# A change to a kernel

A Trainium2 kernel in raw Bass. Each change is traced through the code before it is run; then its result is given, and at the end why.

## The inputs

From the reference program:

~~~python
D_MODEL = 1024
BATCH = 1
SEQ = 256
DEPTH = 2
CHUNK = 64
HEAD_DIM = 64
SWA_HEADS = 8
SWA_KV_HEADS = 2
SWA_GROUP = SWA_HEADS // SWA_KV_HEADS
SWA_WINDOW = 128
SWA_WIN_CHUNKS = (SWA_WINDOW + CHUNK - 1) // CHUNK
RWKV_HEADS = 4
RWKV_W_RANK = 64
RWKV_A_RANK = 64
RWKV_G_RANK = 128
RWKV_GN_EPS = 64e-5
FOX_HEADS = 4
FOX_BLOCK = 128
DSA_HEADS = 4
IDX_HEADS = 4
IDX_DIM = 64
DSA_TOPK_MAX = 256
DSA_BLOCK = 128
D_FF = 2816
N_EXPERTS = 8
TOP_K = 2
D_FF_EXPERT = 1408
N_DENSE = (DEPTH + 1) // 2
N_MOE = DEPTH // 2
N_BRANCHES = 4
DN_ALPHA = (2 * DEPTH) ** 0.25
DN_BETA = (8 * DEPTH) ** -0.25
LN_EPS = 1e-5
ATTN_SCALE = HEAD_DIM ** -0.5
IDX_SCALE = IDX_DIM ** -0.5
IDX_W_SCALE = IDX_HEADS ** -0.5
SWA_Q = SWA_HEADS * HEAD_DIM
SWA_KV = SWA_KV_HEADS * HEAD_DIM
RWKV_W = RWKV_HEADS * HEAD_DIM
FOX_W = FOX_HEADS * HEAD_DIM
DSA_W = DSA_HEADS * HEAD_DIM
MIX_WIDTHS = (SWA_Q, RWKV_W, FOX_W, DSA_W)
MIX_WIDTH = SWA_Q + RWKV_W + FOX_W + DSA_W
D_IN = sum(IN_GROUPS)
def setup_inputs(seed=0):
    out = dict(first_inputs(seed))
    for name, value in second_inputs(seed + 1).items():
        if name != "x":
            out[name + "_2"] = value
    return out
def setup_inputs(seed=0):
    import zlib
    import numpy as np
    out = dict(_drawn_inputs(seed))
    spreads = {}
    factors = {'swa_sinks': 8.0,
     'rwkv_w_up': 8.0,
     'rwkv_a0': 7.995,
     'rwkv_k_k': 8.0,
     'rwkv_k_a': 3.975,
     'rwkv_gn_g': 4.98,
     'rwkv_gn_b': 7.933,
     'gate_bias': 3.769,
     'router_b': 4.769,
     'b_mod_2': 2.89,
     'norm_mix_2': 8.0,
     'moba_q_norm_2': 8.0,
     'moba_k_norm_2': 8.0,
     'moba_out_norm_2': 8.0,
     'diff_q_norm_2': 8.0,
     'diff_k_norm_2': 8.0,
     'diff_lambda_2': 4.545,
     'diff_subln_2': 8.0,
     'norm_ffn_2': 7.114}
    for name, (base, spread) in spreads.items():
        noise = np.random.default_rng([zlib.crc32(name.encode()), seed]).standard_normal(out[name].shape)
        drawn = base * np.exp(spread * noise) if base else spread * noise
        out[name] = __import__('jax').numpy.asarray(drawn.astype(out[name].dtype))
    for name, factor in factors.items():
        out[name] = (out[name] * factor).astype(out[name].dtype)
    return out
~~~

## The kernel

This version passes the check below. Parts that the changes do not touch are left out, as marked.

~~~python
from contextlib import ExitStack, contextmanager
import math
import numpy as np
import concourse.bass as bass
from concourse import mybir
F32 = mybir.dt.float32
U32 = mybir.dt.uint32
I32 = mybir.dt.int32
ALU = mybir.AluOpType
ACT = mybir.ActivationFunctionType
AX = mybir.AxisListType.X
P = 128
D = 1024
KT = D // P
SEQ = 256
NT = SEQ // P
DEPTH = 2
HD = 64
# ... lines 19 to 69 left out
class Signals:
# ... lines 71 to 79 left out
    def made(self, kind, *key, by=1):
        self.count[kind] = self.count.get(kind, 0) + by
        self.value[(kind, key)] = (self.count[kind], self.turn is not None)
        return self.sem(kind), by
    def also(self, kind, *key):
        self.value[(kind, key)] = (self.count[kind], self.turn is not None)
    def credit(self, kind):
        return self.known.per_turn[kind] if self.known and kind in CREDITED else 0
    def ready(self, kind, *key, back=0):
        value, looped = self.known.value[(kind, key)] if self.known else (1, False)
        if looped:
            step = self.known.per_turn[kind]
            return self.sem(kind), self.turn * step + (value + self.credit(kind) - back * step)
        return self.sem(kind), value
    @contextmanager
    def turns(self, eng, n, inner=None):
        before = dict(self.count)
        with eng.Fori(0, n) as turn:
            if inner is None:
                self.turn = turn
                yield turn
            else:
                with eng.Fori(0, inner) as place:
                    self.turn = turn * inner + place
                    yield place
# ... lines 105 to 108 left out
def build(nc, a, out, known):
    with ExitStack() as ctx:
        S = Signals(nc, ctx, known)
        made, ready = S.made, S.ready
# ... lines 113 to 116 left out
        xT = sb("xT", [P, KT, SEQ])
# ... lines 118 to 140 left out
        modcol = sb("modcol", [P, DEPTH, 48])
# ... lines 142 to 145 left out
        psum = ctx.enter_context(nc.psum_tensor("psum", [P, 8, 512], F32))
        top = [0]
        def view(*shape, parts=P, at=None):
            n = int(np.prod(shape))
            o = top[0] if at is None else at
            if at is None:
# ... lines 152 to 167 left out
        mix = view(8, SEQ)
# ... lines 169 to 206 left out
        number, before = view(WIDE), view(P)
# ... lines 208 to 219 left out
        x_slots = ([ring[:, (i + BEFORE_MOE) % SLOTS, :] for i in range(SLOTS)] + [oT[:, 0:8, :].rearrange("p a b -> p (a b)"),
                                                            xT[:].rearrange("p a b -> p (a b)")] + x_slots)
# ... lines 222 to 285 left out
        def unit_list(segment):
            kind, l = segment
            if kind == "in":
                w = kview(a["w_in"][l])
                for i in RWKV_IN + FILL_IN:
                    c = units1[i]
                    if c is None:
                        yield ("in", l, i), [(0, 64, w[:, :, IN_DSA + 256:IN_DSA + 320]),
# ... lines 294 to 297 left out
                    else:
                        yield ("in", l, i), [(0, 256, w[:, :, c:c + 256])]
            elif kind == "gate":
                w = kview(a["w_in"][l])
                for cp in range(4):
                    for b in range(4):
                        c = IN_GATE + b * D + cp * 256
                        yield ("gate", l, cp, b), [(0, 256, w[:, :, c:c + 256])]
            elif kind in ("out", "out2"):
                w = kview(a["w_out" if kind == "out" else "w_out_2"][l])
                for k in range(4):
                    yield (kind, l, k), [(None, D, w[:, 2 * k:2 * k + 2, :])]
            elif kind == "in2":
                w = kview(a["w_in_2"][l])
                for i in ORDER2:
                    yield ("in2", l, i), [(0, 256, w[:, :, UNIT * i:UNIT * i + 256])]
        def dense_units(name, w1, w3, w2):
            for s in range(FFN_STEPS):
                yield (name, "w1", s), [(0, UNIT_FF, kview(w1)[:, :, s * UNIT_FF:(s + 1) * UNIT_FF])]
                yield (name, "w3", s), [(0, UNIT_FF, kview(w3)[:, :, s * UNIT_FF:(s + 1) * UNIT_FF])]
                yield (name, "w2", s), [(None, D, kview(w2)[:, 2 * s:2 * s + 2, :])]
        def expert_units():
            ks = [a[n][0].rearrange("e (k p) c -> p e k c", p=P) for n in ("exp_w1", "exp_w3")]
            fs = a["exp_w2"][0].rearrange("e (f p) d -> p e f d", p=P)
            for q in range(SETS):
                es_ = slice(SET * q, SET * q + SET)
                for c in range(BLOCKS - 1):
                    for w, src in zip(("w1", "w3"), ks):
                        for kp in range(KT // 2):
                            yield (w, q, c, kp), [(2, 0, 256, src[:, es_, 2 * kp:2 * kp + 2, 256 * c:256 * c + 256])]
                for kp in range(KT // 2):
                    yield ("w13", q, kp), [(2, P * i, P, src[:, es_, 2 * kp:2 * kp + 2, FF - P:FF])
                                           for i, src in enumerate(ks)]
                for d in range(2):
                    for j in range(FT):
                        yield ("w2", q, d, j), [(1, 0, 512, fs[:, es_, j, 512 * d:512 * d + 512])]
# ... lines 334 to 377 left out
        def _(sp):
            take = slot_of()
            order = []
            def load_tokens(t):
                sp.dma_start(x[:, t, :], a["x"][0, t * P:(t + 1) * P, :]).then_inc(*made("x_in%d" % t, by=16))
            def load(unit, parts):
                slot = take()
                if len(order) >= SLOTS:
                    sp.wait_ge(*ready("pe_job", "unit", *order[-SLOTS][0]))
                for c0, n, src in parts:
                    k = src.shape[1]
                    if c0 is None:
                        dst = ring[:, slot, 0:k * D].rearrange("p (k c) -> p k c", k=k)
                    else:
                        dst = ring[:, slot, :].rearrange("p (k c) -> p k c", k=KT)[:, :, c0:c0 + n]
                    sp.dma_start(dst, src).then_inc(*made("slot%d" % slot, "unit", *unit, by=16))
                order.append((unit, 0))
            load_tokens(0)
            for seg, l in segments:
# ... lines 397 to 399 left out
                elif seg == "moe":
                    def load_expert_unit(u):
                        slot = x_slots[u % X_SLOTS]
                        for n, c0, w, src in x_units[u][1]:
                            dst = slot.rearrange("p (e k c) -> p e k c", e=SET, k=n)
                            for x_ in range(SET):
                                sp.dma_start(dst[:, x_, :, c0:c0 + w] if n > 1 else dst[:, x_, 0, c0:c0 + w],
                                             src[:, x_]).then_inc(S.sem("x_slot%d" % (u % X_SLOTS)), 16)
                    assert len(order) == BEFORE_MOE
                    for u in range(AHEAD):
                        sp.wait_ge(*ready("pe_job", "unit", *order[u - SLOTS][0]))
# ... lines 411 to 425 left out
                    del order[:]
# ... lines 427 to 436 left out
        def _(pool):
            barrier = barrier_of(pool)
            def step(ins, *key):
                ins.then_inc(*made("pool", *key))
                pool.wait_ge(S.sem("pool"), S.count["pool"])
# ... lines 442 to 492 left out
            def spread_rows(l):
                pool.wait_ge(*ready("dve", "mod_ready", l))
                for i in range(2):
                    col = 16 + 24 * i
                    step(pool.tensor_tensor(g_diag[:, i], ident[:].unsqueeze(1).broadcast_to([P, KT, P]),
                                            modcol[:, l, col:col + KT].unsqueeze(2).broadcast_to([P, KT, P]),
# ... lines 499 to 547 left out
        def _(act):
            barrier = barrier_of(act)
            def step(ins, *key):
                ins.then_inc(*made("act", *key))
            def two(v):
                return v.rearrange("p (a b) -> p a b", a=2)
            def dma(dst, src):
                act.dma_start(dst, src).then_inc(*made("param", by=16))
            def load_rows(l, g, b, *key):
                for i, r in enumerate((g, b)):
                    act.dma_start(rows[:, i, :], r.rearrange("(o d) -> o d", o=1).broadcast_to([P, D]))\
                        .then_inc(*made("rows", *key, by=16))
            def keep_mod_rows(l):
                act.wait_ge(*ready("pe_job", "mod_rows", l))
                step(act.copy(mod_rows[0:97, 0:4, :].rearrange("p c f -> p (c f)"),
                              psum[0:97, 0:2, :].rearrange("p b f -> p (b f)")), "mod_kept", l)
                step(act.copy(mod_rows[0:97, 4:6, :].rearrange("p c f -> p (c f)"), psum[0:97, 3, :]), "mod_kept", l)
                act.wait_ge(*ready("act", "mod_kept", l))
                for g in range(4):
# ... lines 567 to 576 stand in the diff
                for s in range(1, FFN_STEPS):
                    act.wait_ge(*ready("pe_job", "P1", *key, s))
                    if s >= 2:
                        act.wait_ge(*ready("dve", "C11", *key, s - 1))
                    step(act.copy(part[:], psum[:, FIRST_BANK, 0:UNIT_FF]), "P1", *key, s)
                    act.wait_ge(*ready("dve", "C21", *key, s))
                    step(act.activation(hh[:, 0:2, :], hh[:, 0:2, :], ACT.Silu), "silu", *key, s)
            def experts():
                act.wait_ge(*ready("dve", "rounds"))
                n_rounds = act.value_load(rounds_i[0:1, 0:1], min_val=1, max_val=3)
                def xstep(ins, *key):
                    ins.then_inc(*made("x_act", *key))
                def keep_tokens(q):
                    for k in range(0, KT, 2):
                        act.wait_ge(*ready("x_pe", "gather", q, k))
# ... lines 592 to 637 left out
            def fill(l, n, banks):
                for _ in range(n):
# ... lines 640 to 643 left out
                    if j >= len(FILL_IN):
                        cp, b = gate_place(j - len(FILL_IN))
                        for i in range(2):
                            c = 2 * cp + i
                            step(act.activation(zb[:, b, c, :], bank[:, i * 256:i * 256 + 256],
                                                ACT.Identity, bias=prm(l, "gate_b", b * KT + c)), "filled", l, j)
# ... lines 650 to 670 left out
            def norm_root(t, *key):
                act.wait_ge(*ready("dve", "var", *key, t))
                step(act.activation(sd[:, t:t + 1], mv[:, t, 1:2], ACT.Sqrt, bias=eps[:, 0:1]), "sd", *key, t)
            def exps(l, i, u):
                b = i % 2
                act.wait_ge(*ready("dve", "nm", l, u))
                for qt, (k0, nk) in enumerate(KEYS):
                    for h in range(2):
                        s = Sm[:, i % 4, h, k0:k0 + nk]
                        step(act.activation(s, s, ACT.Exp, bias=nm[:, b, qt, h:h + 1],
# ... lines 681 to 697 left out
            def load_params():
# ... lines 699 to 702 left out
                with nc.allow_non_contiguous_dma(reason="a few vectors of at most 1024 numbers"):
                    for l in range(DEPTH):
                        for name, n in PARAMS:
# ... lines 706 to 715 left out
                            c0 = poff[name][0]
                            dst = par_rows[c0:c0 + n, l, :]
# ... lines 718 to 729 left out
            for l in range(DEPTH):
                if l == 0:
                    transposed(("b1", l), 0)
                    transposed(("b1", l), 1)
# ... lines 734 to 745 left out
                act.wait_ge(*ready("dve", "mix", l))
                step(act.activation(tanh_w[0:64, :], mix[0:64, 6, :], ACT.Tanh), "tanh", l)
                step(act.activation(mix[:, 7, :], mix[:, 7, :], ACT.Sigmoid), "sig_g", l)
                act.wait_ge(*ready("pe_job", "w_up", l))
                for ct in range(2):
                    step(act.activation(sw[:, ct, :], psum[:, 0, ct * 256:ct * 256 + 256], ACT.Sigmoid,
                                        bias=prm(l, "w0", ct)), "sw", l)
                act.wait_ge(*ready("pe_job", "a_up", l))
                for ct in range(2):
                    step(act.activation(av[:, ct, :], psum[:, 1, ct * 256:ct * 256 + 256], ACT.Sigmoid,
                                        bias=prm(l, "a0", ct)), "a", l)
# ... lines 757 to 760 left out
                step(act.activation(sq[:], psum[:, 3, :].rearrange("p (a b) -> p a b", a=2), ACT.Sqrt,
                                    bias=eps[:, 3:4]), "kk_norm", l)
# ... lines 763 to 794 left out
                step(act.activation(sq[:], psum[:, 5, :].rearrange("p (a b) -> p a b", a=2), ACT.Sqrt,
                                    bias=eps[:, 1:2], scale=1.0 / HD), "gn", l)
# ... lines 797 to 803 left out
                step(act.activation(fox_t[0:4, 1, :], fox_t[0:4, 1, :], ACT.Ln, bias=1.0), "fox_ln", l)
# ... lines 805 to 819 left out
                transposed(("f1", l), 0)
# ... lines 821 to 823 left out
                transposed(("f1", l), 1)
# ... lines 825 to 831 left out
                if l == 0:
                    warm_roots("ln2", l)
                    norm_root(0, "ln2", l)
                    transposed(("b1", 1), 0)
                    norm_root(1, "ln2", l)
                    act.wait_ge(*ready("dve", "ln", "ln2", l, NT - 1))
                    transposed(("b1", 1), 1)
            def row_sum(which, l, t):
                act.wait_ge(*(ready("dve", "res", l, t) if which == "ffn" else ready("dve", "ln", "ln2", 1, t) if l == 0
                              else ready("dve", "acc", "ffn2", 0, t)))
                step(act.activation(xs[:, t, :], x[:, t, :], ACT.Square, accum_out=ss16[:, t:t + 1]),
                     "ms", which, l, t)
                act.wait_ge(*ready("act", "ms", which, l, t))
                step(act.activation(sd[:, t:t + 1], ss16[:, t:t + 1], ACT.Sqrt, bias=eps[:, 2:3],
                                    scale=1.0 / D), "rms", which, l, t)
# ... lines 847 to 857 stand in the diff
                    step(act.copy(grow[:, i, :], psum[:, 4 + 2 * i:6 + 2 * i, :].rearrange("p b f -> p (b f)")),
                         "grow", l, i)
            def square_heads(l, n):
                i = ORDER2[n]
                act.wait_ge(*ready("pe_job", "in2", l, i))
                q = QK.index(i)
                if q >= 2:
                    act.wait_ge(*ready("dve", "headsum", l, QK[q - 2]))
                step(act.activation(tsq[:, q % 2, :], psum[:, n % 2, :], ACT.Square, scale=HD ** -0.5), "sq", l, i)
            def head_roots(l, n):
                i = ORDER2[n]
                b = QK.index(i) % 2
                act.wait_ge(*ready("dve", "headsum", l, i))
                step(act.activation(ri8[:, b], ss8[:, b], ACT.Ln, bias=eps[:, 2:3]), "headlog", l, i)
                act.wait_ge(*ready("act", "headlog", l, i))
# ... lines 873 to 886 left out
            def exp2(l, p):
# ... lines 888 to 890 left out
                for qt, (k0, nk) in enumerate(KEYS):
                    for h in range(2):
                        s = Sm2[:, p % 4, h, k0:k0 + nk]
                        step(act.activation(s, s, ACT.Exp, bias=nm[:, p % 2, qt, h:h + 1],
# ... lines 895 to 917 left out
            for l in range(DEPTH):
                if l == 0:
                    warm_roots("ln2", 1)
                    norm_root(0, "ln2", 1)
                    row_sum("mix", l, 0)
                    norm_root(1, "ln2", 1)
                    modulate("mix", l, 0)
                    row_sum("mix", l, 1)
                else:
                    warm_roots("mix", l)
                    row_sum("mix", l, 0)
                    modulate("mix", l, 0)
                    row_sum("mix", l, 1)
                modulate("mix", l, 1)
# ... lines 932 to 1005 left out
                warm_roots("ffn", l)
                row_sum("ffn", l, 0)
                modulate("ffn", l, 0)
                row_sum("ffn", l, 1)
                modulate("ffn", l, 1)
                feed_forward("ffn2", l)
        @block.tensor
        def _(pe):
            barrier = barrier_of(pe)
            take = slot_of()
            def job(ins, *key):
                ins.then_inc(*made("pe_job", *key))
            def unit(*key):
                slot = take()
                pe.wait_ge(*ready("slot%d" % slot, "unit", *key))
                return ring[:, slot, :]
            def used(*key):
                S.also("pe_job", "unit", *key)
            def turn(src, tag, t, made_by=None):
                if made_by is not None:
                    pe.wait_ge(*ready("dve", *made_by, t))
# ... lines 1027 to 1044 stand in the diff
                    dst = psum[:, (0, 0, 1, 1, 3, 3)[c], (c % 2) * 256:(c % 2) * 256 + 256]
                    for g in range(4):
                        ins = pe.matmul(dst[32 * g:32 * g + 1, :], ones[:, 0:1], pmod[:, 6 * g + c, :],
                                        start=True, stop=True)
                job(ins, "mod_rows", l)
            def turn_mod(l, bank):
                pe.wait_ge(*ready("mod_turned", l))
                ins = pe.transpose(psum[:, bank, 0:48], mod_turned[0:48, :], ident[0:48, 0:48])
                job(ins, "mod_columns", l)
            def spread(l):
                pe.wait_ge(*ready("pool", "g_diag", l))
                if l == 0:
                    pe.wait_ge(*ready("dve", "var", "ln2", 1, 0))
                    pe.wait_ge(*ready("act", "warm", "ln2", 1))
                for i in range(2):
# ... lines 1060 to 1064 left out
            def fill(l, n, banks):
                for _ in range(n):
# ... lines 1067 to 1073 left out
                    if key == ("in", l, 9):
                        for t in range(NT):
                            ins = token_tile(psum[:, bank, t * 256:t * 256 + 256], w, 0, 256, t)
                    elif key in (("in", l, 2), ("in", l, 11)):
                        n_tok = P if key[2] == 2 else HD + 8
                        channel_tile(psum[:, bank, 0:256], w, 0, P)
                        for t in range(NT):
                            ins = token_tile(psum[:, bank, 256 + t * n_tok:256 + (t + 1) * n_tok], w, P, n_tok, t)
                    else:
                        for i in range(2):
                            ins = channel_tile(psum[:, bank, i * 256:i * 256 + 256], w, i * P, P)
                    job(ins, "fill", l, j)
                    used(*key)
                    fill_in[bank] = j
            filled, fill_in = [0], {}
            def channel_tile(dst, w, c0, m, act_t=xT):
                for k in range(KT):
# ... lines 1091 to 1099 stand in the diff
                pe.wait_ge(*ready("dve", "g", *key, s))
                for f in range(2):
                    for t in tiles:
                        for h in range(2):
                            ins = pe.matmul(psum[:, 4 + 2 * t + h, :],
                                            gT[:, s % 2, f * 256 + t * P:f * 256 + t * P + P],
                                            w2[:, f * D + h * 512:f * D + h * 512 + 512],
                                            start=(s == 0 and f == 0), stop=(s == FFN_STEPS - 1 and f == 1))
                return ins
            def downed(ins, key, s):
                job(ins, "down", *key, s)
                used(key, "w2", s)
            def product(bank, half, weights, tokens):
                for f in range(2):
                    dst = psum[:, bank, half * 256 + f * P:half * 256 + f * P + P]
                    for k in range(4):
                        ins = pe.matmul(dst, weights[:, k, f * P:f * P + P], tokens[:, k, :],
                                        start=(k == 0), stop=(k == 3))
                return ins
# ... lines 1119 to 1128 stand in the diff
                        if t == 1:
                            job(ins, ("h1", "h3")[i], *key, 0)
                            used(key, ("w1", "w3")[i], 0)
            def dense(key, hand_over):
                first_step(key, hand_over)
                x11, x12, x21, x22 = [xT[:, 4 * (i // 2):4 * (i // 2) + 4, P * (i % 2):P * (i % 2) + P]
                                      for i in range(4)]
                w2 = unit(key, "w2", 0)
                last = FFN_STEPS - 1
                for s in range(1, FFN_STEPS):
                    w1, w3 = [unit(key, w, s).rearrange("p (k c) -> p k c", k=KT) for w in ("w1", "w3")]
                    if s >= 2:
                        pe.wait_ge(*ready("act", "P1", *key, s - 1))
                    job(product(FIRST_BANK, 0, w1[:, 0:4, :], x11), "P1", *key, s)
                    if s >= 2:
# ... lines 1144 to 1393 left out
            def project(l, n):
# ... lines 1395 to 1399 left out
                for t in range(NT):
                    ins = token_tile(psum[:, n % 2, t * 256:t * 256 + 256], w, 0, 256, t)
# ... lines 1402 to 1469 left out
                                    w[:, (k % 2) * D + h * 512:(k % 2) * D + h * 512 + 512],
                                    start=(k == 0), stop=(k == KT - 1))
                if k == KT - 1:
                    job(ins, "out2", l, t)
                elif t == 1 and k % 2 == 1:
                    job(ins, "out2", l, "row", k // 2)
                if t == 1 and k % 2 == 1:
                    used("out2", l, k // 2)
            joined = {}
            for l in range(DEPTH):
                if l == 0:
                    pe.wait_ge(*ready("pool", "ident"))
                first = []
                for t in range(NT):
# ... lines 1484 to 1496 stand in the diff
                        if t == 1:
                            job(ins, "in", l, i)
                            used("in", l, i)
                for i in RWKV_IN[2:4]:
                    w = unit("in", l, i)
                    for j in range(2):
                        ins = channel_tile(psum[:, RAW_BANK[i], j * 256:j * 256 + 256], w, j * P, P)
                    job(ins, "in", l, i)
                    used("in", l, i)
                fill_in.clear()
                fill(l, 1, (6,))
                if l == 0:
                    pe.wait_ge(S.sem("param"), N_PARAM_LOADS * 16)
                    for i in range(DEPTH):
# ... lines 1511 to 1513 left out
                else:
                    turn_mod(0, PAR_BANK)
# ... lines 1516 to 1521 left out
                for ct in range(2):
                    ins = pe.matmul(psum[:, 1, ct * 256:ct * 256 + 256], lora[64:128, l, 0, ct * P:ct * P + P],
                                    mix[64:128, 6, :], start=True, stop=True)
                job(ins, "a_up", l)
                pe.wait_ge(*ready("act", "sig_g", l))
                for ct in range(2):
                    ins = pe.matmul(psum[:, 2, ct * 256:ct * 256 + 256], lora[:, l, 1, ct * P:ct * P + P],
                                    mix[:, 7, :], start=True, stop=True)
# ... lines 1530 to 1538 left out
                def token_copy(i, g):
                    src = (mix[:, 4:6, :], Bh[:], kh[:])[i]
# ... lines 1541 to 1660 left out
                attention(l)
                barrier()
                fill_in.clear()
                fill(l, G[8], (0, 1))
                pe.wait_ge(*ready("wb", l))
                for c in range(KT):
                    if c >= 2:
                        pe.wait_ge(*ready("dve", "prod", l, c - 2))
                    for b in range(4):
                        rows_of = (range(0, 4), range(4, 6), range(6, 8), range(8, 10))[b]
                        dst = psum[:, 4 + 2 * (c % 2) + b // 2, (b % 2) * 256:(b % 2) * 256 + 256]
                        for k in rows_of:
                            ins = pe.matmul(dst, (wb_first[:, k] if k < 5 else wb_last[:, k - 5])[:, c * P:c * P + P], oT[:, k, :],
                                            start=(k == rows_of[0]), stop=(k == rows_of[-1]))
                    job(ins, "branch", l, c)
# ... lines 1676 to 1688 stand in the diff
                    pe.wait_ge(*ready("dve", "router_logits"))
                    experts()
            for l in range(DEPTH):
# ... lines 1692 to 1706 stand in the diff
                if l == 1:
                    spread(1)
                del turned_last[:]
                project(l, 2)
                turn_heads(l, 0)
                project(l, 3)
                turn_heads(l, 1)
                project(l, 4)
                turn_heads(l, 3)
                scores2(l, 0)
                project(l, 5)
                turn_heads(l, 4)
                turn_probs2(l, 0)
                scores2(l, 1)
                project(l, 6)
# ... lines 1722 to 1760 left out
                join(l, 1, 0)
                turn_probs2(l, 7)
                weigh2(l, 6)
                join(l, 1, 1)
                join(l, 1, 2)
                turn_outs(l, 6)
                weigh2(l, 7)
                join(l, 1, 3)
                join(l, 0, 6)
                turn_outs(l, 7)
                join(l, 1, 4)
                join(l, 0, 7)
                join(l, 1, 5)
                join(l, 1, 6)
# ... lines 1775 to 1781 stand in the diff
            barrier = barrier_of(dve)
            def step(ins, *key):
                ins.then_inc(*made("dve", *key))
                dve.wait_ge(S.sem("dve"), S.count["dve"])
            def xstep(ins, *key):
                ins.then_inc(*made("x_dve", *key))
                value = S.count["x_dve"] + S.credit("x_dve")
                dve.wait_ge(S.sem("x_dve"), S.turn * (known.per_turn["x_dve"] if known else 1) + value)
            def free(ins, *key):
                ins.then_inc(*made("dve", *key))
            def two(v):
                return v.rearrange("p (a b) -> p a b", a=2)
            def norm_sums(src, t, *key):
                for h in range(2):
                    free(dve.bn_stats(stat[:, t, h, :], src[:, t, h * 512:h * 512 + 512]))
# ... lines 1797 to 1805 left out
            def mod_columns(l, bank):
                dve.wait_ge(*ready("pe_job", "mod_columns", l))
                step(dve.tensor_tensor(modcol[:, l, :], psum[:, bank, 0:48], prm(l, "b_mod", 0, 48), ALU.add))
                for i, name in enumerate(("norm_mix", "norm_ffn")):
                    sc = modcol[:, l, 8 + 24 * i:16 + 24 * i]
                    step(dve.scalar_tensor_tensor(out=sc, in0=sc, scalar=1.0, in1=prm(l, name, 0, 8), op0=ALU.add,
                                                  op1=ALU.mult), "mod_ready", l)
            def modulation(l, first, end):
                for m in range(first, end):
                    j, k = 2 * (m // KT), m % KT
                    for i in (j, j + 1):
                        w = mod_slots[i % 4][:, k * UNIT:(k + 1) * UNIT]
                        if k == 0:
                            dve.wait_ge(*ready("modw%d" % (i % 4), l, i))
                            free(dve.tensor_scalar(pmod[:, i, :], w, cond[:, 0:1], None, ALU.mult))
                        else:
                            dve.wait_ge(S.sem("dve"), S.count["dve"] - 1)
                            free(dve.scalar_tensor_tensor(out=pmod[:, i, :], in0=w, scalar=cond[:, k:k + 1],
                                                          in1=pmod[:, i, :], op0=ALU.mult, op1=ALU.add),
                                 "mod", l, i)
            def weight_sums(key, s):
                for w in ("w1", "w3"):
                    dve.wait_ge(*ready("slot%d" % ring_place[key, w, s], "unit", key, w, s))
                w1, w3 = [ring[:, ring_place[key, w, s], :].rearrange("p (k c) -> p k c", k=KT) for w in ("w1", "w3")]
                if s >= 2:
                    dve.wait_ge(*ready("pe_job", "P75", *key, s - 1))
                step(dve.tensor_tensor(wsum1[:], w3[:, 0:4, :], w3[:, 4:8, :], ALU.add))
                free(dve.tensor_tensor(w3[:, 0:4, :], w1[:, 0:4, :], w3[:, 0:4, :], ALU.subtract))
                step(dve.tensor_tensor(wsum2[:], wsum1[:], w1[:, 0:4, :], ALU.subtract))
                if s >= 2:
                    dve.wait_ge(*ready("pe_job", "P34", *key, s - 1))
                free(dve.tensor_tensor(wsum4[:], w1[:, 4:8, :], wsum2[:], ALU.subtract), "wsums", key, s)
            def token_sums(key):
# ... lines 1839 to 1848 stand in the diff
                free(dve.tensor_tensor(xsum[:, 3], x21, xsum[:, 1], ALU.subtract), "xsums", *key)
            def dense(key):
                def some_modulation(i):
                    if key in MOD_HOME and i < n_some:
                        every = KT * MOD_UNITS // 2
                        modulation(MOD_HOME[key], every * i // n_some, every * (i + 1) // n_some)
                n_some = 2 * FFN_STEPS - 3
                weight_sums(key, 1)
                token_sums(key)
                dve.wait_ge(*ready("act", "silu", *key, 0))
                dve.wait_ge(*ready("pe_job", "h3", *key, 0))
                free(dve.tensor_tensor(two(gT[:, 0, :]), hh[:, 0:2, :], two(psum[:, 1, :]), ALU.mult), "g", *key, 0)
                some_modulation(0)
                for s in range(1, FFN_STEPS):
                    dve.wait_ge(*ready("act", "P1", *key, s))
# ... lines 1864 to 1881 left out
                    free(dve.tensor_tensor(gT[:, s % 2, :].rearrange("p (f t c) -> p t f c", f=2, t=NT),
# ... lines 1883 to 2021 left out
            def probs(l, i, u):
# ... lines 2023 to 2028 left out
                for qt, (k0, nk) in enumerate(KEYS):
                    s = Sm[:, i % 4, :, k0:k0 + nk]
                    free(dve.tensor_tensor(s, s, rc[:, b, qt, :].unsqueeze(2).broadcast_to([P, 2, nk]),
                                           ALU.mult), "p", l, u)
            def outs(l, i, u):
# ... lines 2034 to 2036 left out
                free(dve.tensor_copy(oT[:, tile, :], psum[:, 6, 0:SEQ]), "o", l, u)
# ... lines 2038 to 2059 left out
            def head_sums(l, n):
# ... lines 2061 to 2063 left out
                free(dve.tensor_reduce(ss8[:, b], tsq[:, b, :].rearrange("p (h d) -> p h d", d=HD), AX, ALU.add),
# ... lines 2065 to 2070 left out
            def heads(l, n):
# ... lines 2072 to 2082 left out
                for t in range(NT):
                    qr = tq[:, b, t * 256:t * 256 + 256].rearrange("p (h d) -> p h d", d=HD)
                    rt = rope[:, 0, t].rearrange("p h a b -> p h (a b)")
                    for side in range(2):
                        free(dve.tensor_tensor(rope[:, 1, t, :, side, :],
# ... lines 2088 to 2090 left out
                    free(dve.tensor_tensor(rt, qr[:, :, 0:2 * ROPE_HALF],
# ... lines 2092 to 2097 left out
            def masked(l, p):
# ... lines 2099 to 2107 left out
                for qt, (k0, nk) in enumerate(KEYS):
                    free(dve.tensor_reduce(mx[:, p % 2, qt, :], s[:, :, k0:k0 + nk], AX, ALU.max))
                dve.wait_ge(S.sem("dve"), S.count["dve"])
                step(dve.tensor_scalar(nm[:, p % 2], mx[:, p % 2], -1.0, None, ALU.mult), "nm2", l, p)
            def differ(l, p):
# ... lines 2113 to 2116 left out
                for qt, (k0, nk) in enumerate(KEYS):
                    s = Sm2[:, p % 4, :, k0:k0 + nk]
                    free(dve.scalar_tensor_tensor(out=s[:, 0, :], in0=s[:, 1, :], scalar=cf[:, p % 2, qt:qt + 1],
                                                  in1=s[:, 0, :], op0=ALU.mult, op1=ALU.add), "p2", l, p)
            def out_sums(l, p):
# ... lines 2122 to 2126 left out
                free(dve.tensor_tensor(den_sq[:, b, 0:m], den_p, den_p, ALU.mult))
                free(dve.tensor_reduce(os4[:, b, 0:m], usq[:, b].rearrange("p (s d) -> p s d", d=d), AX, ALU.add))
                dve.wait_ge(S.sem("dve"), S.count["dve"])
                free(dve.scalar_tensor_tensor(out=os4[:, b, 0:m], in0=den_sq[:, b, 0:m], scalar=RMS_EPS * d,
                                              in1=os4[:, b, 0:m], op0=ALU.mult, op1=ALU.add), "outsum", l, p)
            def norm_outs(l, p):
# ... lines 2133 to 2137 left out
                free(dve.tensor_tensor(om[:, p].rearrange("p t (h d) -> p (t h) d", d=d),
                                       psum[:, 3, 256 * b:256 * b + 256].rearrange("p (s d) -> p s d", d=d),
                                       ro4[:, b, 0:m].unsqueeze(2).broadcast_to([P, m, d]), ALU.mult), "om", l, p)
            for l in range(DEPTH):
# ... lines 2142 to 2149 left out
                else:
                    mod_columns(0, PAR_BANK)
                    dve.wait_ge(*ready("act", "in", l, 5))
                step(dve.tensor_tensor(mix[:], raw[:, :, 0:SEQ], raw[:, :, 1:], ALU.subtract))
                for i in range(8):
                    step(dve.scalar_tensor_tensor(out=mix[:, i, :], in0=mix[:, i, :], scalar=prm(l, "mu", i),
                                                  in1=raw[:, i, 1:], op0=ALU.mult, op1=ALU.add), "mix", l)
                r, k, v = mix[:, 0:2, :], mix[:, 2:4, :], mix[:, 4:6, :]
# ... lines 2158 to 2177 left out
                for ct in range(2):
# ... lines 2179 to 2181 left out
                    step(dve.tensor_tensor(KR[:, ct, :, 1, :], ch(mix[:, 0:2, :]), ch(Wc), ALU.mult))
# ... lines 2183 to 2188 left out
                for c in range(NC):
                    dve.wait_ge(*ready("pe_job", "gram", l, c))
                    for i, dst in enumerate((AB, GR)):
                        free(dve.tensor_tensor(dst[:, 2 * c:2 * c + 2].rearrange("p m a b -> p m (a b)"),
# ... lines 2193 to 2204 left out
                for lv in range(1, 6):
                    for g in range(2):
                        dve.wait_ge(*ready("pe_job", "TUT", l, lv, g))
                        for i, t in enumerate((T, TT)):
                            tg = t[:, 4 * g:4 * g + 4, :].rearrange("p m c -> p (m c)")
                            free(dve.tensor_tensor(tg, tg, psum[:, 4 * g + 1, 256 * i:256 * i + 256], ALU.add),
# ... lines 2211 to 2297 left out
                    step(dve.tensor_scalar(wts[:, :, 0], e2, 1.0, None, ALU.add))
                    step(dve.reciprocal(wts[:, :, 0], wts[:, :, 0]))
                    step(dve.tensor_tensor(wts[:, :, 1], wts[:, :, 0], e2, ALU.mult))
                if l == 0:
                    dense(("ffn1", 0))
                    dve.wait_ge(*ready("rows", "ln2", 0))
                    for t in range(NT):
                        add_dense("ffn1", 0, t)
                        norm_sums(x, t, "ln2", 0)
                        norm_rows(x, t, "ln2", 0)
                else:
                    experts()
            def scaled(which, l, t):
                dve.wait_ge(*ready("act", "rms", which, l, t))
                step(dve.reciprocal(rs[:, t:t + 1], sd[:, t:t + 1]))
# ... lines 2313 to 2323 stand in the diff
                    norm_sums(acc, 0, "ln2", 1)
                    norm_rows(acc, 0, "ln2", 1)
                    norm_sums(acc, 1, "ln2", 1)
                    scaled("mix", l, 0)
                    norm_rows(acc, 1, "ln2", 1)
# ... lines 2329 to 2335 stand in the diff
                scaled("mix", l, 1)
                modulate("mix", l, 1)
                dve.wait_ge(*ready("lam_rows", l))
                for i in range(2):
                    step(dve.tensor_tensor(lam_rows[:, 2 * i, :], lam_rows[:, 2 * i, :], lam_rows[:, 2 * i + 1, :],
                                           ALU.mult))
                    step(dve.tensor_reduce(lam[:, i:i + 1], lam_rows[:, 2 * i, :], AX, ALU.add), "lam_sums", l)
                dve.wait_ge(*ready("act", "lam", l))
                step(dve.tensor_tensor(lam[:, 4:5], lam[:, 3:4], lam[:, 2:3], ALU.subtract))
                step(dve.tensor_scalar(lam[:, 5:6], lam[:, 4:5], -lambda_init(l), None, ALU.add))
                dve.wait_ge(*ready("pool", "tables", l))
                head_sums(l, 0)
                heads(l, 0)
                head_sums(l, 1)
                heads(l, 1)
# ... lines 2351 to 2396 left out
                for t in range(NT):
                    residual2(t)
                    scaled("ffn", l, t)
                    modulate("ffn", l, t)
# ... lines 2401 to 2438 left out
~~~

## The check

Each version is built for the chip and then run in the instruction-level simulator with its race detector on. The run must end, and the outputs must be finite and agree with the reference within bounds. A version can fail by a data race, a semaphore race, a deadlock, NaN or inf, wrong values, a read of memory that it has not written, or a refusal by the build. The simulator fills memory that was never written with NaN and refuses most reads of bytes that still belong to an earlier tile.

## Change 1, to the kernel above

~~~diff
--- before.py
+++ after.py
@@ -567,10 +567,10 @@
                     act.dma_start(mod_turned[12 * g:12 * g + 12, :], mod_rows[32 * g:32 * g + 1]
                                   .rearrange("o c (s f) -> o (c s) f", f=P)).then_inc(*made("mod_turned", l, by=16))
             def transposed(tag, t):
-                act.wait_ge(*ready("pe_job", "xt", *tag, t))
                 for j in range(2):
+                    act.wait_ge(*ready("pe_job", "xt", *tag, t, j))
                     step(act.copy(xT[:, 4 * j:4 * j + 4, t * P:t * P + P],
-                                  psum[:, 2 * t + j, :].rearrange("p (a b) -> p a b", a=4)), "xt", *tag, t)
+                                  psum[:, 2 * t + j, :].rearrange("p (a b) -> p a b", a=4)), "xt", *tag, t, j)
             def dense(key):
                 act.wait_ge(*ready("pe_job", "h1", *key, 0))
                 step(act.activation(hh[:, 0:2, :], two(psum[:, 0, :]), ACT.Silu), "silu", *key, 0)
@@ -847,11 +847,11 @@
             def modulate(which, l, t):
                 i = 0 if which == "mix" else 1
                 act.wait_ge(*ready("dve", "mod_ready", l))
-                act.wait_ge(*ready("pe_job", "xt", which, l, t))
+                act.wait_ge(*ready("pe_job", "xt", which, l, t, 1))
                 for k in range(4, KT):
-                    step(act.activation(xT[:, k, t * P:t * P + P], psum[:, 2 * t + 1, (k - 4) * P:(k - 4) * P + P],
+                    step(act.activation(xT[:, k, t * P:t * P + P], psum[:, 3, (k - 4) * P:(k - 4) * P + P],
                                         ACT.Identity, scale=modcol[:, l, 8 + 24 * i + k:9 + 24 * i + k],
-                                        bias=modcol[:, l, 24 * i + k:24 * i + k + 1]), "modulated", which, l, t)
+                                        bias=modcol[:, l, 24 * i + k:24 * i + k + 1]), "modulated", which, l, t, k)
             def keep_rows(l):
                 for i in range(2):
                     act.wait_ge(*ready("pe_job", "spread", l, i))
@@ -1027,18 +1027,31 @@
                 for k in range(KT):
                     ins = pe.transpose(psum[:, 2 * t + k // 4, (k % 4) * P:(k % 4) * P + P],
                                        src[:, t, k * P:k * P + P], ident[:])
-                job(ins, "xt", *tag, t)
+                    if k % 4 == 3:
+                        job(ins, "xt", *tag, t, k // 4)
             def turn_scaled(which, l, t):
                 pe.wait_ge(*ready("dve", "diag", which, l, t))
                 if which == "mix" and t == 1:
                     pe.wait_ge(*ready("dve", "mod_ready", l))
                 for k in range(KT):
-                    ins = pe.matmul(psum[:, 2 * t + k // 4, (k % 4) * P:(k % 4) * P + P],
+                    ins = pe.matmul(psum[:, 2 + k // 4, (k % 4) * P:(k % 4) * P + P],
                                     x[:, t, k * P:k * P + P], diag[:, t, :], start=True, stop=True)
-                job(ins, "xt", which, l, t)
+                    if k % 4 == 3:
+                        job(ins, "xt", which, l, t, k // 4)
+            def copied(tag, t):
+                def wait(k):
+                    if k % 4 == 0:
+                        pe.wait_ge(*ready("act", "xt", *tag, t, k // 4))
+                return range(KT), wait
             def modulated(which, l, t):
-                pe.wait_ge(*ready("dve", "modulated", which, l, t))
-                pe.wait_ge(*ready("act", "modulated", which, l, t))
+                def wait(k):
+                    pe.wait_ge(*ready("dve" if k < 4 else "act", "modulated", which, l, t, k))
+                return (0, 4, 1, 5, 2, 6, 3, 7), wait
+            def arrived(order, wait, n):
+                for k in order:
+                    if n == 0:
+                        wait(k)
+                    yield k
             def add_mod(l):
                 pe.wait_ge(*ready("dve", "mod", l, MOD_UNITS - 1))
                 for c in range(6):
@@ -1091,9 +1104,9 @@
                     ins = pe.matmul(dst, w[:, k * 256 + c0:k * 256 + c0 + m], act_t[:, k, :],
                                     start=(k == 0), stop=(k == KT - 1))
                 return ins
-            def token_tile(dst, w, c0, n, t, act_t=xT):
-                for k in range(KT):
-                    ins = pe.matmul(dst, act_t[:, k, t * P:t * P + P], w[:, k * 256 + c0:k * 256 + c0 + n],
+            def token_tile(dst, w, c0, n, t, order=range(KT)):
+                for k in order:
+                    ins = pe.matmul(dst, xT[:, k, t * P:t * P + P], w[:, k * 256 + c0:k * 256 + c0 + n],
                                     start=(k == 0), stop=(k == KT - 1))
                 return ins
             def down(key, s, w2, tiles=(0, 1)):
@@ -1119,10 +1132,10 @@
             def first_step(key, hand_over):
                 wt = [unit(key, w, 0) for w in ("w1", "w3")]
                 for t in range(NT):
-                    hand_over(t)
+                    order, wait = hand_over(t)
                     for i in range(2):
                         for f in range(2):
-                            for k in range(KT):
+                            for k in arrived(order, wait, i + f):
                                 ins = pe.matmul(psum[:, i, f * 256 + t * P:f * 256 + t * P + P],
                                                 wt[i][:, k * 256 + f * P:k * 256 + f * P + P],
                                                 xT[:, k, t * P:t * P + P], start=(k == 0), stop=(k == KT - 1))
@@ -1484,13 +1497,13 @@
                     if l == 0:
                         pe.wait_ge(S.sem("x_in%d" % t), 16)
                     turn(x, ("b1", l), t, ("ln", "ln2", 0) if l == 1 else None)
-                    pe.wait_ge(*ready("act", "xt", "b1", l, t))
+                    order, wait = copied(("b1", l), t)
                     for n, i in enumerate(RWKV_IN[0:2]):
                         if t == 0:
                             first.append(unit("in", l, i))
                         for j in range(2):
                             o = j * 256 + t * P
-                            for k in range(KT):
+                            for k in arrived(order, wait, n + j):
                                 ins = pe.matmul(psum[:, RAW_BANK[i], o:o + P],
                                                 first[n][:, k * 256 + j * P:k * 256 + j * P + P],
                                                 xT[:, k, t * P:t * P + P], start=(k == 0), stop=(k == KT - 1))
@@ -1676,13 +1689,13 @@
                 out_rows(l)
                 def normalised(t):
                     turn(x, ("f1", l), t, ("ln", "ln1", l))
-                    pe.wait_ge(*ready("act", "xt", "f1", l, t))
+                    return copied(("f1", l), t)
                 if l == 0:
                     dense(("ffn1", 0), normalised)
                 else:
                     for t in range(NT):
-                        normalised(t)
-                        for k in range(KT):
+                        order, wait = normalised(t)
+                        for k in arrived(order, wait, 0):
                             ins = pe.matmul(psum[:, 4, t * 8:t * 8 + 8], xT[:, k, t * P:t * P + P], router[:, k, :],
                                             start=(k == 0), stop=(k == KT - 1))
                     job(ins, "router")
@@ -1692,15 +1705,15 @@
                 if l == 0:
                     spread(0)
                 else:
-                    turn_mod(1, 3)
+                    turn_mod(1, 1)
                 first = []
                 for t in range(NT):
                     turn_scaled("mix", l, t)
-                    modulated("mix", l, t)
+                    order, wait = modulated("mix", l, t)
                     for n in range(2):
                         if t == 0:
                             first.append(unit("in2", l, ORDER2[n]))
-                        ins = token_tile(psum[:, n, t * 256:t * 256 + 256], first[n], 0, 256, t)
+                        ins = token_tile(psum[:, n, t * 256:t * 256 + 256], first[n], 0, 256, t, arrived(order, wait, n))
                         if t == 1:
                             job(ins, "in2", l, ORDER2[n])
                             used("in2", l, ORDER2[n])
@@ -1775,7 +1788,7 @@
                 join(l, 1, 7)
                 def gated(t):
                     turn_scaled("ffn", l, t)
-                    modulated("ffn", l, t)
+                    return modulated("ffn", l, t)
                 dense(("ffn2", l), gated)
         @block.vector
         def _(dve):
@@ -1839,10 +1852,10 @@
                 x11, x12, x21, x22 = [xT[:, 4 * (i // 2):4 * (i // 2) + 4, P * (i % 2):P * (i % 2) + P]
                                       for i in range(4)]
                 if key[0] == "ffn1":
-                    dve.wait_ge(*ready("act", "xt", "f1", 0, 1))
+                    dve.wait_ge(*ready("act", "xt", "f1", 0, 1, 1))
                 else:
-                    dve.wait_ge(*ready("act", "modulated", "ffn", key[1], 1))
-                    dve.wait_ge(*ready("dve", "modulated", "ffn", key[1], 1))
+                    dve.wait_ge(*ready("act", "modulated", "ffn", key[1], 1, KT - 1))
+                    dve.wait_ge(*ready("dve", "modulated", "ffn", key[1], 1, 3))
                 step(dve.tensor_tensor(xsum[:, 0], x12, x11, ALU.subtract))
                 free(dve.tensor_tensor(xsum[:, 2], x22, x12, ALU.subtract))
                 step(dve.tensor_tensor(xsum[:, 1], x22, xsum[:, 0], ALU.subtract))
@@ -2313,11 +2326,11 @@
                 step(dve.tensor_scalar(diag[:, t, :], ident[:], rs[:, t:t + 1], None, ALU.mult), "diag", which, l, t)
             def modulate(which, l, t):
                 i = 0 if which == "mix" else 1
-                dve.wait_ge(*ready("pe_job", "xt", which, l, t))
+                dve.wait_ge(*ready("pe_job", "xt", which, l, t, 0))
                 for k in range(4):
-                    free(dve.tensor_scalar(xT[:, k, t * P:t * P + P], psum[:, 2 * t, k * P:k * P + P],
+                    free(dve.tensor_scalar(xT[:, k, t * P:t * P + P], psum[:, 2, k * P:k * P + P],
                                            modcol[:, l, 8 + 24 * i + k:9 + 24 * i + k],
-                                           modcol[:, l, 24 * i + k:24 * i + k + 1], ALU.mult, ALU.add), "modulated", which, l, t)
+                                           modcol[:, l, 24 * i + k:24 * i + k + 1], ALU.mult, ALU.add), "modulated", which, l, t, k)
             for l in range(DEPTH):
                 if l == 0:
                     dve.wait_ge(*ready("rows", "ln2", 1))
@@ -2329,7 +2342,7 @@
                 else:
                     add_dense("ffn2", 0, 0)
                     scaled("mix", l, 0)
-                    mod_columns(1, 3)
+                    mod_columns(1, 1)
                 modulate("mix", l, 0)
                 if l == 1:
                     add_dense("ffn2", 0, 1)
~~~

### Trace

1. The diff, in order.
 - ACT `transposed`: one wait and one key per half j; banks 2t+j as before.
 - ACT `modulate`: waits on xt half 1, reads bank 3 for both t, and uses a key per k.
 - PE `turn`: a job after k=3 and after k=7.
 - PE `turn_scaled`: banks 2 and 3 for both t, with two jobs.
 - New `copied` and `arrived`, and a rewritten `modulated`: an order of k plus a wait emitted inside the matmul loop.
 - `token_tile`: takes `order`, drops `act_t`.
 - `first_step`, the b1 loop, the router and the mix projection all consume `arrived`.
 - `turn_mod(1, 3)` becomes `turn_mod(1, 1)`, and `mod_columns(1, 3)` becomes `mod_columns(1, 1)`.
 - DVE `token_sums`: waits on the new keys.
 - DVE `modulate`: waits on half 0, reads bank 2, and uses a key per k.

2. `arrived` and the accumulation flags. The order for modulated tokens is `(0, 4, 1, 5, 2, 6, 3, 7)`. The first k is 0, so `start=(k == 0)` falls on the first matmul, and the last is 7, so `stop` falls on the last. `range(KT)` gives the same ends. `order` is a tuple or a range, so calling `arrived(order, wait, i + f)` four times in `first_step` restarts it each time. The mix call passes a fresh generator to each `token_tile`, which is consumed once. Waits are emitted only for n == 0, and that trip covers all eight k before any later trip, because PE handles its stream in order. In the copied form k=0 waits for half 0 and k=4 for half 1; k=1..3 and 5..7 ride on those, since one ACT copy covers four k.

3. Keys. ACT makes `("xt", *tag, t, j)`, j = 0, 1; `copied` reads `t, k // 4`, which is 0 or 1. DVE makes modulated k=0..3, ACT k=4..7; `wait(k)` picks dve for k < 4 and act otherwise. PE makes `xt ... k // 4`; DVE takes half 0 and ACT half 1. `token_sums` reads `("xt", "f1", 0, 1, 1)`, act k = `KT - 1` = 7 and dve k = 3, all of which are made. Those are the last values for t=1, and t=0 has smaller counts on the same semaphores. Whether an omitted line still uses an old key cannot be seen; the printed lines hold none.

4. Does `turn_scaled` for t=1 overwrite banks 2 and 3 while t=0 is still being read? In the mix loop, PE issues `turn_scaled(t=0)`, then the n=0 tile with waits dve k=0, act 4, dve 1, act 5, dve 2, act 6, dve 3, act 7. Each increment hangs on the reading instruction itself, so it marks the end of that read. Only after these does PE reach `turn_scaled("mix", l, 1)`. In `first_step` the trip i=0, f=0 does the same. Bank reuse is ordered in both.

5. Is there a collision inside one t? After job half 0, DVE reads bank 2 while PE writes k=4..7 into bank 3: two different banks. ACT then reads bank 3 beside DVE on bank 2, also apart. PE starts the projection into bank 0 (`psum[:, n, ...]`, n=0) while banks 2 and 3 are read. The old banks 0 and 1 for t=0 would have met that write; the new ones do not. The Trainium skill's page on PSUM sets the collision rule by bank and quadrant, and these pairs hold different banks.

6. The copied form keeps banks 0 and 1 for t=0. `first_step` at k=0 writes bank 0 after ACT finished half 0, which was bank 0. ACT may still be reading bank 1. Trip i=0, f=0 writes bank 0 only; bank 1 is written from i=1, after the wait at k=4. For t=1 the turns are in banks 2 and 3 and the products in 0 and 1. ACT's `silu` on bank 0 waits for the `h1` job, made only at t == 1. The router writes bank 4, away from all the turned banks.

7. The b1 loop writes `RAW_BANK[i]`, whose value is left out. The hazard would be RAW_BANK of the first unit equal to 1, written after half 0 while ACT copies bank 1. Banks 2 and 3 are ruled out for the first two units, since the t=1 turn would destroy their t=0 results. If the first were bank 0, half 0 guards it; 4 or above is free of the turn. Only the value 1 breaks, and no printed line shows it.

8. `turn_mod(1, 1)`: who holds bank 1? PE waits `mod_turned`, whose DMAs follow both ACT copies of `mod_rows` (banks 0, 1 and 3). ffn2 layer 0's last `down` waits on `g` of the last step, and the DVE count behind it covers DVE's earlier reads. DVE then reads bank 1 in `mod_columns(1, 1)`. The next PE write to bank 1 is the n=1 tile, after dve modulated k=3, which DVE issues after the `step`s of `mod_columns`. The n=0 tile writes bank 0 only. The t=0 `turn_scaled` goes to banks 2 and 3 without a `mod_ready` wait, and needs none, since the columns moved out of bank 3. `mod_columns` reads bank 1 while PE may write bank 2 or 3: apart.

9. Could banks 2 and 3 still be in use when t=0 now arrives there? Layer 0 mix: `diag` t=0 comes from `scaled`, after `experts()` and `norm_sums(acc, 1)` in DVE order; its `step` waits for the whole dve count, so DVE's expert work lies behind it. Layer 1: `add_dense("ffn2", 0, 1)` comes later than t=0, but the dense sums sit in `4 + 2 * t + h`, banks 4 to 7. `spread` uses banks 4 to 7 as well.

10. The ffn hand-over: `turn_scaled("ffn", l, 0)` can run before `residual2(1)` has read its sums. The out2 banks are in an omitted line. `join(l, 1, 0)` is issued before `weigh2(l, 6)` and `weigh2(l, 7)`, while `norm_outs` reads bank 3 in both halves, so t=1's live sums would hardly be in bank 3. Whether they could touch bank 2 is not shown. Bank 3's last reading, `om` for pair 7, would precede `turn_outs(l, 7)` and the joins after it.

11. Early writes to xT: DVE may now write k=0..3 before PE finishes the second half of the turn. Those matmuls read `x` and `diag`, or `src` and `ident`, not xT. PE's earlier reads of xT precede job half 0 in its order, and matmuls complete in order. The t=1 columns P..2P are disjoint from those t=0 matmuls read.

12. Deadlock: PE waits on dve and act for t; DVE needs xt half 0, ACT needs half 1 and `mod_ready`. All of these are signalled before PE's waits. DVE issues `modulate` t=0 before `scaled` t=1, and ACT issues it before `row_sum` t=1 in layer 0 and layer 1 alike. No cycle appears.

13. Weighing: no printed line gives a fault. The riskiest new access is t=1 rewriting banks 2 and 3; the eight waits that `arrived` emits at n == 0 close it. The unseen RAW_BANK and out2 banks leave a small remainder, which would be a data race or wrong values. The forecast is a pass.

Verdict before the run: it passes the check (chance of passing: 84 in 100).

### Result

The version passed the check. It also gave the right result on a Trainium2 chip.

## Why change 1 passed

A near version failed with a data race:

~~~text
PsumBankConflict: PSUM bank conflict (core 0): PE WRITE(psum) and the earlier DVE READ(psum) both use PSUM bank 0, partitions 0-31, and nothing orders them: the earlier instruction is DVE instruction #982 and engine PE is only synchronized with DVE instructions through #979.
[cut]
~~~

From that version to this one:

~~~diff
--- before.py
+++ after.py
@@ -850,5 +850,5 @@
                 act.wait_ge(*ready("pe_job", "xt", which, l, t, 1))
                 for k in range(4, KT):
-                    step(act.activation(xT[:, k, t * P:t * P + P], psum[:, 2 * t + 1, (k - 4) * P:(k - 4) * P + P],
+                    step(act.activation(xT[:, k, t * P:t * P + P], psum[:, 3, (k - 4) * P:(k - 4) * P + P],
                                         ACT.Identity, scale=modcol[:, l, 8 + 24 * i + k:9 + 24 * i + k],
                                         bias=modcol[:, l, 24 * i + k:24 * i + k + 1]), "modulated", which, l, t, k)
@@ -1023,5 +1023,5 @@
                 S.also("pe_job", "unit", *key)
             def turn(src, tag, t, made_by=None):
-                if made_by:
+                if made_by is not None:
                     pe.wait_ge(*ready("dve", *made_by, t))
                 for k in range(KT):
@@ -1035,5 +1035,5 @@
                     pe.wait_ge(*ready("dve", "mod_ready", l))
                 for k in range(KT):
-                    ins = pe.matmul(psum[:, 2 * t + k // 4, (k % 4) * P:(k % 4) * P + P],
+                    ins = pe.matmul(psum[:, 2 + k // 4, (k % 4) * P:(k % 4) * P + P],
                                     x[:, t, k * P:k * P + P], diag[:, t, :], start=True, stop=True)
                     if k % 4 == 3:
@@ -1706,5 +1706,5 @@
                     spread(0)
                 else:
-                    turn_mod(1, 3)
+                    turn_mod(1, 1)
                 first = []
                 for t in range(NT):
@@ -2329,5 +2329,5 @@
                 dve.wait_ge(*ready("pe_job", "xt", which, l, t, 0))
                 for k in range(4):
-                    free(dve.tensor_scalar(xT[:, k, t * P:t * P + P], psum[:, 2 * t, k * P:k * P + P],
+                    free(dve.tensor_scalar(xT[:, k, t * P:t * P + P], psum[:, 2, k * P:k * P + P],
                                            modcol[:, l, 8 + 24 * i + k:9 + 24 * i + k],
                                            modcol[:, l, 24 * i + k:24 * i + k + 1], ALU.mult, ALU.add), "modulated", which, l, t, k)
@@ -2343,5 +2343,5 @@
                     add_dense("ffn2", 0, 0)
                     scaled("mix", l, 0)
-                    mod_columns(1, 3)
+                    mod_columns(1, 1)
                 modulate("mix", l, 0)
                 if l == 1:
~~~

The easiest break is PE writing a projection into a bank still being read by `modulate`. In the order `(0, 4, 1, 5, 2, 6, 3, 7)` PE waits only for DVE's k=0 and then issues its first matmul into bank 0, in the mix tile and in `first_step` alike. DVE's reads for k=1 to 3 are still open.

The near version read `psum[:, 2 * t, ...]`, which at t=0 is bank 0. Its message fits: PE was ordered through DVE #979, and #982 is three later, as k=3 is three after k=0. The message does not name the loop it met; of the two, the mix loop of layer 0 runs first.

Here `turn_scaled` writes `psum[:, 2 + k // 4, ...]`, DVE reads bank 2 and ACT bank 3, so the matmuls into 0 and 1 meet no open read. Reuse of 2 and 3 at t=1 is ordered, because all eight waits of t=0 come first. Before the change, whole-tile waits on both engines protected bank 0. The deciding rule, two engines on one bank and quadrant must be ordered, is in the Trainium skill's PSUM page and in the message. `turn_mod(1, 1)` and `mod_columns(1, 1)` move the modulation columns off bank 3, which t=0 now overwrites.

The trace in hindsight. The forecast was right. Step 5 decided it: it saw that DVE's old bank 0 for t=0 would have met the write of the n=0 tile. Step 4 then closed the reuse of banks 2 and 3. One detail of step 5 is false: the n=0 tile writes bank 0 only, and bank 1 is first written by the n=1 tile, after all eight waits, so the old bank 1 would not have met that write. Steps 7, 8, 9 and 10 rested partly on left-out lines: the value of `RAW_BANK`, the earlier users of bank 1, the expert code, and the out2 banks; step 10 guessed that live sums "would hardly be in bank 3". The pass settles those doubts for the simulator's checks, and on the chip the result was right.

To carry over. When one wait for a whole tile is split into waits per piece, check whether the consumer's first write goes to a PSUM bank from which another engine still reads the later pieces.
